# A change to a kernel

A Trainium2 kernel in raw Bass. Each change is traced through the code before it is run; then its result is given, and at the end why.

## The inputs

From the reference program:

~~~python
D_MODEL = 1024
BATCH = 1
SEQ = 512
DEPTH = 1
DEC_BATCH = 1
DEC_SEQ = 32
PAST_LEN = 128
CHUNK = 64
QBLOCK = 128
H_D = 4
DK_D = 64
DV_D = 128
H_R = 4
DK_R = 128
DV_R = 128
MIX_WIDTH = H_D * DV_D + H_R * DV_R
IN_COLS = 2 * H_D * 2 * DK_D + H_D * DV_D + 2 * H_R * DK_R + 2 * H_R * DV_R
N_MEM = 256
H_X = 4
HD_X = D_MODEL // H_X
PEER_HEADS = 8
N_KEYS = 128
N_EXPERTS = N_KEYS * N_KEYS
PEER_TOPK = 16
D_KEY = 256
PEER_BLOCK = 256
EPS = 1e-6
kernel_name = 'hybrid_diffattn_retnet_peer_stream_step'
_drawn_inputs = setup_inputs
def setup_inputs(seed: int = 0) -> dict:
    key = jax.random.key(seed)
    ks = jax.random.split(key, 32)
    nrm = lambda k, shape, s: jax.random.normal(k, shape, jnp.float32) * s
    gain = lambda k, shape: 1.0 + 0.01 * jax.random.normal(k, shape, jnp.float32)
    return {
        'x_prompt': nrm(ks[0], (BATCH, SEQ, D_MODEL), 1.0),
        'x_sample': nrm(ks[1], (DEC_BATCH, DEC_SEQ, D_MODEL), 1.0),
        'mem_prompt': nrm(ks[2], (BATCH, N_MEM, D_MODEL), 1.0),
        'cache_da_k': nrm(ks[3], (DEPTH, DEC_BATCH, PAST_LEN, H_D, 2, DK_D), 1.0),
        'cache_da_v': nrm(ks[4], (DEPTH, DEC_BATCH, PAST_LEN, H_D, DV_D), 1.0),
        'state_ret': nrm(ks[5], (DEPTH, DEC_BATCH, H_R, DK_R, DV_R), 1.0),
        'cache_mem_k': nrm(ks[6], (DEPTH, DEC_BATCH, N_MEM, H_X, HD_X), 1.0),
        'cache_mem_v': nrm(ks[7], (DEPTH, DEC_BATCH, N_MEM, H_X, HD_X), 1.0),
        'g_mix': gain(ks[8], (DEPTH, D_MODEL)),
        'w_in': nrm(ks[9], (DEPTH, D_MODEL, IN_COLS), D_MODEL ** -0.5),
        'lam_q1': nrm(ks[10], (DEPTH, DK_D), 0.1),
        'lam_k1': nrm(ks[11], (DEPTH, DK_D), 0.1),
        'lam_q2': nrm(ks[12], (DEPTH, DK_D), 0.1),
        'lam_k2': nrm(ks[13], (DEPTH, DK_D), 0.1),
        'g_da': gain(ks[14], (DEPTH, H_D, DV_D)),
        'g_ret': gain(ks[15], (DEPTH, H_R, DV_R)),
        'w_out': nrm(ks[16], (DEPTH, MIX_WIDTH, D_MODEL), MIX_WIDTH ** -0.5),
        'g_cross': gain(ks[17], (DEPTH, D_MODEL)),
        'g_mem': gain(ks[18], (DEPTH, D_MODEL)),
        'w_xq': nrm(ks[19], (DEPTH, D_MODEL, D_MODEL), D_MODEL ** -0.5),
        'w_xk': nrm(ks[20], (DEPTH, D_MODEL, D_MODEL), D_MODEL ** -0.5),
        'w_xv': nrm(ks[21], (DEPTH, D_MODEL, D_MODEL), D_MODEL ** -0.5),
        'w_xo': nrm(ks[22], (DEPTH, D_MODEL, D_MODEL), D_MODEL ** -0.5),
        'g_ffn': gain(ks[23], (DEPTH, D_MODEL)),
        'w_pq': nrm(ks[24], (DEPTH, D_MODEL, PEER_HEADS * D_KEY), D_MODEL ** -0.5),
        'peer_k1': nrm(ks[25], (DEPTH, PEER_HEADS, N_KEYS, D_KEY // 2), (D_KEY // 2) ** -0.5),
        'peer_k2': nrm(ks[26], (DEPTH, PEER_HEADS, N_KEYS, D_KEY // 2), (D_KEY // 2) ** -0.5),
        'peer_u': nrm(ks[27], (DEPTH, N_EXPERTS, D_MODEL), D_MODEL ** -0.5),
        'peer_v': nrm(ks[28], (DEPTH, N_EXPERTS, D_MODEL), PEER_HEADS ** -0.5),
        'g_final': gain(ks[29], (D_MODEL,)),
    }
def setup_inputs(seed=0):
    import zlib
    import numpy as np
    out = dict(_drawn_inputs(seed))
    spreads = {}
    factors = {'g_mix': 2.877,
     'lam_q1': 5.719,
     'g_da': 19.953,
     'g_ret': 5.601,
     'g_cross': 8.0,
     'g_mem': 5.785,
     'g_ffn': 29.264,
     'g_final': 34.167,
     'cache_da_k': 7.273,
     'cache_da_v': 8.0}
    for name, (base, spread) in spreads.items():
        noise = np.random.default_rng([zlib.crc32(name.encode()), seed]).standard_normal(out[name].shape)
        drawn = base * np.exp(spread * noise) if base else spread * noise
        out[name] = __import__('jax').numpy.asarray(drawn.astype(out[name].dtype))
    for name, factor in factors.items():
        out[name] = (out[name] * factor).astype(out[name].dtype)
    return out
~~~

## The kernel

This version passes the check below. Parts that the changes do not touch are left out, as marked.

~~~python
from contextlib import ExitStack
import numpy as np
import concourse.bass as bass
from concourse import mybir
ALU = mybir.AluOpType
ACT = mybir.ActivationFunctionType
AX_X = mybir.AxisListType.X
F32 = mybir.dt.float32
F32R = mybir.dt.float32r
BF16 = mybir.dt.bfloat16
U32 = mybir.dt.uint32
P = 128
D = 1024
C = D // P
TP, TS = 512, 32
T = TP + TS
# ... lines 17 to 56 left out
NG = TS
ND = 416
NCHUNK = ND // CTOK
ROWS3 = ND - (NT - 2) * P
PACK = P // ROWS3
SLOTS_OF = (TOPK,) * (NT - 2) + (TOPK // PACK,)
BATCH_ROW = tuple(range(ROWS3, P, NG)) + (0,)
NB = len(BATCH_ROW)
SPARSE = [(slice(max(at, ROWS3), 2 * at), NT - 2) for at in (P // 4, P // 2) if 2 * at > ROWS3] + [(slice(0, NG), NT - 1)]
U1_GROUPS = 1
EXP_HEADS = ((0, 1), (1, 2), (2, 4), (4, 6), (6, 8))
EXP_AFTER = (0, 1, 6, 12, 18)
EARLY = 2
LOW_EVERY = 4.6
ZEROS = 64
ZROW = ND * KEYS * KEYS // (ZEROS * P)
ZW = ZROW // 4
# ... lines 74 to 79 stand in the diff
KG = P // NG
STEPS = P // KG
VROWS = 4
NROWS = NB * STEPS
ROW_FROM = 14
ROW_EVERY = (KEYS - 10 - ROW_FROM) / NROWS
class Plan:
    def __init__(self, nc, start):
        self.nc, self.end, self.start_of = nc, start, {}
    def place(self, name, shape, dt=F32):
        at = -(-self.end // 32) * 32
        self.start_of[name] = at
        self.end = at + (2 if dt == BF16 else 4) * int(np.prod(shape[1:]))
        return self.nc.alloc_sbuf_tensor_at(name, shape, dt, offset=at)
class Steps:
    def __init__(self, eng, sem):
        self.eng, self.sem, self.here = eng, sem, 0
# ... lines 97 to 99 left out
    def link(self, ins):
        ins.then_inc(self.sem, 1)
        self.here += 1
        self.eng.wait_ge(self.sem, self.here)
def encoder_step(nc, d):
    with ExitStack() as whole:
        def sem(name):
            return whole.enter_context(nc.semaphore(name))
        plan = Plan(nc, nc.sbuf_base)
        xT = plan.place("xT", [P, C, T])
        sq = plan.place("sq", [P, 2, T])
        sq_sum = plan.place("sq_sum", [P, T])
        rms = plan.place("rms", [P, T])
        ident = plan.place("ident", [P, P])
        ones = plan.place("ones", [P, P])
        eps = plan.place("eps", [P, 2])
        gains = plan.place("gains", [P, 5, C])
# ... lines 117 to 123 left out
        bank = [whole.enter_context(nc.psum_tensor(f"bank{b}", [P, 512], F32)) for b in range(8)]
# ... lines 125 to 127 left out
        sq_ready, sq_used, rms_ready = sem("sq_ready"), sem("sq_used"), sem("rms_ready")
        sums_ready = sem("sums_ready")
        h_ready = sem("h_ready")
# ... lines 131 to 164 left out
        dif_ready, gexp_ready, head_ready = sem("dif_ready"), sem("gexp_ready"), sem("head_ready")
        zero_ready, zero_landed = sem("zero_ready"), sem("zero_landed")
        scattered = [sem(f"scattered{t}") for t in range(NT - 1)]
        act_stored = [sem(f"act_stored{j}") for j in range(GROUP)]
        gate_ready, odd_ready = sem("gate_ready"), sem("odd_ready")
        mixed_high, mixed_low, last_low = sem("mixed_high"), sem("mixed_low"), sem("last_low")
        wf_ready, whi_ready = sem("wf_ready"), sem("whi_ready")
        ag_landed = [sem("ag_landed0"), sem("ag_landed1")]
        gu_landed, w_made = [sem("gu_landed0"), sem("gu_landed1")], sem("w_made")
        w_ready, y_ready, y_taken = sem("w_ready"), sem("y_ready"), sem("y_taken")
        low_ready = sem("low_ready")
        diag_ready, spread_ready, xg_ready = sem("diag_ready"), sem("spread_ready"), sem("xg_ready")
        samp_ready, shuf_landed = sem("samp_ready"), sem("shuf_landed")
        sact_landed = [sem(f"sact_landed{b}") for b in range(NB)]
# ... lines 179 to 184 stand in the diff
        hs = [halves.place(n, [P, C, T], F32R) for n in ("h_hi", "h_lo")]
        us01 = [halves.place(n, [P, 2, C, P], F32R) for n in ("u_hi", "u_lo")]
        front = Plan(nc, halves.end)
        def fr(name, shape, dt=F32):
            return front.place(name, shape, dt)
        dist = fr("dist", [P, TP])
        dist_s = fr("dist_s", [P, PAST + TS])
        decay = fr("decay", [P, HEADS, P])
        cross_scale = fr("cross_scale", [P, HEADS, P])
        mixedT = fr("mixedT", [P, C, T])
        memT = fr("memT", [P, C, MEM])
        memn = fr("memn", [P, C, MEM])
        hp = fr("hp", [P, NPAR])
        qdT, kdT, qrT, krT, grT = (fr(n, [P, T]) for n in ("qdT", "kdT", "qrT", "krT", "grT"))
        vd, vr, kn = (fr(n, [P, NT, P]) for n in ("vd", "vr", "kn"))
        ck, cv, st_in = fr("ck", [P, PAST]), fr("cv", [P, P]), fr("st_in", [P, P])
        S = fr("S", [P, 2, 2, TP])
# ... lines 202 to 217 left out
        over_mem = Plan(nc, front.start_of["memT"])
        h2 = [over_mem.place("h2_hi", [P, C, T], F32R)]
        assert over_mem.end <= front.start_of["kdT"]
        over_S = Plan(nc, front.start_of["S"])
        h2.append(over_S.place("h2_lo", [P, C, T], F32R))
        assert over_S.end <= front.start_of["st"]
        assert front.end <= ZEROS_AT
        zeros = Plan(nc, ZEROS_AT).place("zeros", [P, ZW])
        first = Plan(nc, halves.end)
        us23 = [first.place(n, [P, 2, C, P], F32R) for n in ("u_hi_2", "u_lo_2")]
        us = [[us01[k][:, q] for q in range(2)] + [us23[k][:, q] for q in range(2)] for k in range(2)]
        late_at = first.end
        spare = Plan(nc, plan.start_of["wring"] + 4 * 4 * C * P)
        actb = spare.place("actb", [P, GROUP, T])
# ... lines 232 to 237 stand in the diff
        assert over_w.end <= plan.end
        hx = [hx_w[:, c] for c in range(5)] + [sq[:, 0], sq[:, 1], sq_sum[:]]
        ret = Plan(nc, late_at)
        sc = ret.place("sc", [P, PH, 2, NT, KEYS])
        scores_now = ret.place("scores_now", [P, 2, NT, KEYS])
        pk = ret.place("pk", [P, 2, 2, KEYS])
        qpT = ret.place("qpT", [P, 2, T])
        hit = ret.place("hit", [P, NT * TOPK, TOPK])
        same = ret.place("same", [P, TOPK * (PH - 1) * TOPK])
        more = ret.place("more", [P, NT - 1, TOPK])
        scr = ret.place("scr", [P, TOPK * TOPK])
        cand = ret.place("cand", [P, TOPK, TOPK])
        v16 = ret.place("v16", [P, 2, NT, TOPK])
        i16 = ret.place("i16", [P, 2, NT, TOPK], U32)
# ... lines 252 to 268 left out
        picked = Plan(nc, plan.start_of["sq"])
# ... lines 270 to 277 left out
        assert picked.end <= plan.start_of["sq_sum"]
        after_hs = Plan(nc, plan.end)
        vrow = after_hs.place("vrow", [P, VROWS, D])
        acc = after_hs.place("acc", [P, NB, D])
        assert after_hs.end <= halves.start_of["u_hi"]
        late = Plan(nc, late_at)
        w_hi = late.place("w_hi", [P, RING, TP], F32R)
        w_lo = late.place("w_lo", [P, RING, ND], F32R)
        aring = [late.place(n, [P, GROUP, ND]) for n in ("a0", "a1")]
        gring = [late.place(n, [P, GROUP, ND]) for n in ("g0", "g1")]
        wf = late.place("wf", [P, 2, ND])
        assert late.end <= late_at + 56 * 1024
        table_of_gates = d["gates"].rearrange("c p g k -> (c p g k)")
        gate_cells = table_of_gates.rearrange("(n one) -> n one", one=1)
        gate_zeros = table_of_gates.rearrange("(n p r w) -> n p r w", n=ZEROS, p=P, w=ZW)
        gate_groups = table_of_gates.rearrange("(g j p t) -> g p j t", j=GROUP, p=P, t=ND)
        over_h = Plan(nc, plan.end)
        yT = over_h.place("yT", [P, C, T])
# ... lines 296 to 301 stand in the diff
            return slice(h * HT, (h + 1) * HT)
        def tile_cols(t):
            return slice(TILES[t][0], TILES[t][0] + TILES[t][1])
        CONSTS = [(ident, "ident"), (ones, "ones"), (eps, "eps"), (gains, "gains"), (par, "par"),
                  (iota, "iota"), (lam_in, "lam"), (dist, "dist"), (decay, "decay"),
                  (cross_scale, "cross_scale")]
        NCONST = 16 * (len(CONSTS) + 1)
        NORM_MIX, NORM_MEM, NORM_CROSS, NORM_FFN, NORM_FINAL = range(5)
        H_FINAL = 2 * C
        MIXED_EARLY = [c for c in range(C) if c % HEADS < HEADS - 1]
        MIXED_LAST = [HEADS - 1, 2 * HEADS - 1]
        CROSS_EARLY, CROSS_LAST = list(range(2 * (HEADS - 1))), [2 * HEADS - 2, 2 * HEADS - 1]
        def made(i, u):
            return i * TURN + (U_FIRST + u + 1)
        def room(i, u):
# ... lines 317 to 326 left out
        def _(sp):
# ... lines 328 to 331 left out
            for q in range(4):
                sp.dma_start(xT[:, 2 * q:2 * q + 2], d["x"][:, 2 * q:2 * q + 2]).then_inc(x_landed[q], 16)
# ... lines 334 to 373 left out
            def clear(n):
                sp.dma_start(gate_zeros[n],
                             zeros[:][:, None, :].to_broadcast([P, ZROW // ZW, ZW])).then_inc(zero_landed, 16)
# ... lines 377 to 569 left out
                    for j in range(GROUP):
                        sp.wait_ge(act_stored[j], 16 + 16 * (KEYS // GROUP))
                if q:
                    sp.wait_ge(w_ready, q * GROUP + GROUP)
                    if q + 2 < WEIGHED:
                        load_acts(group_at(q + 2), (q + 1) % 2)
                    else:
                        load_group(group_at(q + 2), (q + 1) % 2)
            def reload_group(used, g, p):
                sp.wait_ge(wf_ready, used * GROUP + GROUP)
                sp.sem_inc(passed, 1)
                load_group(g, p)
            with sp.Fori(0, W0 // 2 - 1) as i:
                for r in range(2):
                    second_tiles(i * 2 + (WEIGHED + r), i * 2 + (r + 1))
# ... lines 585 to 591 stand in the diff
        @block.gpsimd
        def _(pool):
            def low(n, slot, dst, hi):
                pool.wait_ge(hi_ready, n + 1)
                pool.tensor_tensor(dst, wring[:, slot], hi.bitcast(F32), ALU.subtract).then_inc(lo_ready, 1)
            def low_block(n, raw, slot):
                low(n, raw, us[1][slot], us[0][slot])
            def low_odd(before):
                for c in range(1, C, 2):
                    pool.wait_ge(hhi_ready, C * before + c + 1)
                    pool.tensor_tensor(hs[1][:, c], mixedT[:, c], hs[0][:, c].bitcast(F32),
                                       ALU.subtract).then_inc(odd_ready, 1)
            def low_mixed(first, chunks, to):
                for k, c in enumerate(chunks):
                    pool.wait_ge(mixed_high, first + k + 1)
# ... lines 607 to 680 left out
            def gather_row(n):
                b, j = n // STEPS, n % STEPS
                if n >= VROWS:
                    pool.wait_ge(row_used, n - VROWS + 1)
# ... lines 685 to 696 left out
            for k in range(KG):
                to, src = slice(NG * k, NG * k + NG), slice(STEPS * k, STEPS * k + STEPS)
                for b, row in enumerate(BATCH_ROW):
                    rows = slice(row, row + NG)
                    pool.dma_start(eidx[to, b], eu[rows, src]).then_inc(shuf_landed, 16)
                    pool.dma_start(gk[to, b], gk_of[rows, src]).then_inc(shuf_landed, 16)
                    pool.dma_start(aidx[to, b], au[rows, src]).then_inc(shuf_landed, 16)
            pool.wait_ge(shuf_landed, 16 * KG * 3 * NB)
            pool.wait_ge(unit_done, 4 + 2 * (NPQ + KEYS))
            for n in range(VROWS):
                gather_row(n)
            for j in range(GROUP):
                pool.wait_ge(act_stored[j], 16 + 16 * (KEYS // GROUP))
            for j in range(STEPS):
                gather_activation(0, j)
            cells = [(b, j) for b in range(1, NB) for j in range(STEPS)]
            for n in range(VROWS, NROWS):
                if cells:
# ... lines 715 to 720 stand in the diff
                pe.wait_ge(sq_used, C * (k + 1) + 2)
                if k:
                    pe.wait_ge(rms_ready, k)
                if n == T:
                    pe.matmul(bank[6][:, 0:HT], ones[:], sq_sum[:, 0:HT], start=True, stop=True)
                    m = pe.matmul(bank[7][:, 0:HT], ones[:], sq_sum[:, HT:T], start=True, stop=True)
                else:
                    m = pe.matmul(bank[6][:, 0:n], ones[:], sq_sum[:, 0:n], start=True, stop=True)
                if k != NORM_FFN:
                    m.then_inc(sums_ready, 1)
            pe.sem_inc(unit_done, 4)
            pe.wait_ge(const_landed, NCONST)
            norm_sums(NORM_MIX, T)
            def passes(out, whi, wlo, xhi, xlo, first, last):
# ... lines 735 to 737 left out
            def chunk_normed(k, before, c):
                if c % 2:
                    pe.wait_ge(odd_ready, C // 2 * before + (c + 1) // 2)
                else:
                    pe.wait_ge(h_ready, C * k + c + 2)
# ... lines 743 to 836 left out
            def sums(src, ready_sem, value, done):
                pe.wait_ge(ready_sem, value)
                pe.matmul(bank[6][:, 0:HT], ones[:], src[:, 0:HT], start=True, stop=True)
                pe.matmul(bank[7][:, 0:HT], ones[:], src[:, HT:T], start=True, stop=True).then_inc(done, 1)
# ... lines 841 to 920 left out
            pe.wait_ge(h_ready, 2 * C)
# ... lines 922 to 939 left out
            MIXED_READY = {c: k + 1 for k, c in enumerate(MIXED_LAST)}
            CROSS_READY = {c: k + 3 for k, c in enumerate(CROSS_LAST)}
# ... lines 942 to 1035 left out
            def two_heads(i, first, last):
                for j in range(2):
                    for s in range(2):
                        n, outs = i * 4 + (2 * j + s), bank[2:4] if s == 0 else bank[0:2]
                        halves_ready(n + FRONT)
                        if first and j == 0 and s == 0:
                            as_split(outs, 0, C, unit_done, hs)
                            norm_sums(NORM_FFN, T)
                            for t in range(NT):
                                rows = TILES[t][1]
                                m = pe.matmul(bank[7][0:rows, HT + t:HT + t + 1], sq_sum[:, tile_cols(t)],
                                              ones[:, 0:1], start=True, stop=True)
# ... lines 1048 to 1112 left out
            pe.wait_ge(row_used, (NB - 1) * STEPS)
            for c in range(C):
                for b in range(NB - 1):
                    pe.matmul(bank[c][:, ND + b * NG:ND + (b + 1) * NG], acc[:, b, c * P:(c + 1) * P], fold[:],
                              start=False, stop=False)
            second_products(last, 0)
            second_products(last, 1)
            second_ready(KEYS - 2)
            second_ready(KEYS - 1)
            for b in range(C):
                weighed(b, 2, False)
                weighed(b, 3, True).then_inc(y_ready, 1)
            pe.wait_ge(y_taken, 1)
            pe.wait_ge(row_used, NROWS)
            for c in range(C):
                m = pe.matmul(bank[0][:, c * NG:(c + 1) * NG], acc[:, NB - 1, c * P:(c + 1) * P], fold[:],
                              start=True, stop=True)
            m.then_inc(ys_ready, 1)
            pe.wait_ge(sq_used, C * (NORM_FINAL + 1) + 2)
            pe.wait_ge(rms_ready, NORM_FINAL)
# ... lines 1133 to 1145 stand in the diff
            def squares(chunk, src, n, parity):
                act.wait_ge(sq_used, chunk + 1)
                act.activation(sq[:, parity, 0:n], src, ACT.Square).then_inc(sq_ready, 1)
            def roots(k, n):
                if k == NORM_FFN:
                    act.wait_ge(xq_ready, HEADS)
                elif k:
                    act.wait_ge(h_ready, C * k)
                act.wait_ge(sums_ready, k + 1)
                a = None
                for h in range(2 if n == T else 1):
                    w = min(n, HT)
                    a = act.activation(rms[:, h * HT:h * HT + w], bank[6 + h][:, 0:w], ACT.Sqrt, scale=1.0 / D,
                                       bias=eps[:, 0:1])
                a.then_inc(rms_ready, 1)
            def split_high(slot, landed, dst_slot):
                act.wait_ge(w_landed[slot], landed)
                act.activation(us[0][dst_slot], wring[:, slot], ACT.Copy).then_inc(hi_ready, 1)
# ... lines 1164 to 1168 left out
            def high_halves(k):
                for c in range(C):
                    act.wait_ge(hc_ready, C * k + c + 1)
                    act.activation(hs[0][:, c], mixedT[:, c], ACT.Copy).then_inc(hhi_ready, 1)
            def high_mixed(c, to=hs):
                act.activation(to[0][:, c], mixedT[:, c], ACT.Copy).then_inc(mixed_high, 1)
            def output_highs(k, taken, done, blocks, to):
                for m in range(C):
# ... lines 1177 to 1180 left out
                    act.activation(to[0][:, m], xT[:, m], ACT.Copy, scale=gains[:, k, m:m + 1]).then_inc(xh_ready, 1)
                    squares(C * k + m, xT[:, m], T, m % 2)
# ... lines 1183 to 1186 left out
            for c in range(C):
                if c % 2 == 0:
                    act.wait_ge(x_landed[c // 2], 16)
                squares(C * NORM_MIX + c, xT[:, c], T, c % 2)
                if c == 0:
                    act.activation(table, table, ACT.Sqrt)
# ... lines 1193 to 1199 left out
            def unit(n, dst, src, fn=ACT.Copy, scale=1.0):
                act.wait_ge(in_done, n)
                act.activation(dst, src, fn, scale=scale).then_inc(in_taken, 1)
            def unit_T(n, dst, fn=ACT.Copy, scale=1.0, first=0):
                for h in range(2):
                    unit(n + h, dst[:, half(h)], bank[(first + h) % 2][:, 0:HT], fn, scale)
# ... lines 1206 to 1208 left out
            def mixer_turn(i, last):
                def exps(t):
# ... lines 1211 to 1213 left out
                    for m in range(2):
                        s = S[0:rows, t % 2, m, 0:keys]
                        a = act.activation(s, s, ACT.Exp, scale=DK ** -0.5, bias=nmx[0:rows, t % 2, m:m + 1],
                                           accum_out=rs[0:rows, t % 2, m:m + 1])
                    a.then_inc(e_ready, 1)
                def turned(t):
                    rows = TILES[t][1]
                    act.wait_ge(at_ready, i * NT + (t + 1))
                    if t < 4:
                        a = act.activation(aT[:, 0:(t + 1) * P], bank[4][:, 0:(t + 1) * P], ACT.Copy)
                    else:
                        act.activation(aT[:, 0:rows], bank[4][:, 0:rows], ACT.Copy)
                        a = act.activation(aT[0:TS, P:P + rows], bank[4][0:TS, P:P + rows], ACT.Copy)
# ... lines 1227 to 1234 left out
                unit_T(made(i, U_KR), krT, scale=P ** -0.5, first=U_KR)
# ... lines 1236 to 1270 left out
                act.activation(kn[:, 0:4].rearrange("p t n -> p (t n)"), bank[0][:], ACT.Copy,
                               scale=hp[:, TAIL:TAIL + 1])
                act.activation(kn[0:TS, 4], bank[1][0:TS, 0:P], ACT.Copy,
                               scale=hp[0:TS, TAIL_S:TAIL_S + 1]).then_inc(in_taken, 2)
                act.activation(grT[:], grT[:], ACT.Silu).then_inc(gate_ready, 1)
                act.activation(table, eps[:, 0:1], ACT.Sqrt)
# ... lines 1277 to 1283 left out
                act.activation(rmo[:, 0:HT], bank[6][:, 0:HT], ACT.Sqrt, scale=1.0 / (P * sc2), bias=eps[:, 1:2])
                act.activation(rmo[:, HT:T], bank[7][:, 0:HT], ACT.Sqrt, scale=1.0 / (P * sc2),
                               bias=eps[:, 1:2]).then_inc(drms_ready, 1)
                act.wait_ge(ro_ready, i + 1)
                act.activation(ro[:, 0:TP], bank[2][:], ACT.Copy)
                act.activation(ro[:, TP:T], bank[3][:, 0:TS], ACT.Copy).then_inc(ro_copied, 1)
# ... lines 1290 to 1303 left out
                act.activation(rmo[:, 0:HT], bank[6][:, 0:HT], ACT.Sqrt, scale=1.0 / P, bias=eps[:, 0:1])
                act.activation(rmo[:, HT:T], bank[7][:, 0:HT], ACT.Sqrt, scale=1.0 / P,
                               bias=eps[:, 0:1]).then_inc(drms_ready, 1)
                if not last:
                    act.wait_ge(vd_stored, i * 32 + 64)
                    unit_rows(made(i, U_VDT), vd)
                    act.activation(table, eps[:, 0:1], ACT.Exp)
# ... lines 1311 to 1330 left out
            def query_unit(turn, k, first=False):
# ... lines 1332 to 1334 left out
                act.activation(xq_next[b][:, half(h)], out[:, 0:HT], ACT.Copy).then_inc(x_taken, 1)
            def block_after(turn, b):
                split_high(XQ + b, turn * 16 + 16 * (HEADS + 2), b)
            def cross_head(i, last):
                def xexp(t):
                    rows = TILES[t][1]
                    act.wait_ge(xmax_ready, i * NT + (t + 1))
                    act.activation(E[0:rows, t % 2], bank[2 + t % 2][0:rows, 0:MEM], ACT.Exp,
                                   scale=(D // HEADS) ** -0.5, bias=xn[0:rows, t % 2:t % 2 + 1],
                                   accum_out=xr[0:rows, t % 2:t % 2 + 1]).then_inc(xe_ready, 1)
                def xturned(t):
                    rows = TILES[t][1]
                    act.wait_ge(xt_ready, i * NT + (t + 1))
                    act.activation(eT[:].rearrange("p (k n) -> p k n", k=2)[:, :, 0:rows],
                                   bank[4][:, 0:2 * P].rearrange("p (k n) -> p k n", k=2)[:, :, 0:rows],
                                   ACT.Copy).then_inc(xt_taken, 1)
# ... lines 1351 to 1368 left out
            for k in range(4):
# ... lines 1370 to 1372 left out
                if k == 1:
                    roots(NORM_CROSS, T)
                    act.activation(table, eps[:, 0:1], ACT.Exp)
# ... lines 1376 to 1383 left out
            def high(free, slot, landed, dst):
                act.wait_ge(w_landed[slot], landed)
                act.wait_ge(unit_done, free)
                act.activation(dst, wring[:, slot], ACT.Copy).then_inc(hi_ready, 1)
# ... lines 1388 to 1391 left out
            def two_heads(i, first, last):
                for j in range(2):
                    for s in range(2):
                        b = 2 * j + s
                        high(i * 8 + (2 * b + 4), (b + 1) % 4, i * 16 + 16 * (PQ_TURN[(b + 1) % 4] + (b == 3)), us[0][(b + 1) % 2])
                        if last and b == 3:
                            act.wait_ge(hx_ready, C)
                            for c in range(C - 1):
                                act.wait_ge(chunk_free, c + 1)
                                act.activation(hs[0][:, c], hx[c], ACT.Copy).then_inc(xh_ready, 1)
                        for h in range(2):
                            act.wait_ge(unit_done, i * 8 + (4 + 2 * b + h + 1))
                            act.activation(qpT[:, s, half(h)], bank[(2 * b + h + 2) % 4][:, 0:HT],
                                           ACT.Copy).then_inc(unit_taken, 1)
                        if first and b == 0:
                            roots(NORM_FFN, T)
                            for rows, t in ((slice(0, P), slice(0, NT - 1)), (slice(0, TS), slice(NT - 1, NT))):
                                a = act.activation(rcol[rows, t], bank[7][rows, HT + t.start:HT + t.stop], ACT.Sqrt,
                                                   scale=1.0 / D, bias=eps[rows, 0:1])
                            a.then_inc(rcol_ready, 1)
                        if last and b == 3:
                            act.activation(hs[0][:, C - 1], hx[C - 1], ACT.Copy).then_inc(xh_ready, 1)
# ... lines 1414 to 1417 left out
                    for t in range(NT - 1):
                        for s in range(2):
                            act.activation(mine[:, s, t], bank[4 + s][:, t * P:(t + 1) * P], ACT.Copy,
                                           scale=rcol[:, t:t + 1])
                    act.activation(mine[0:TS, :, 4], bank[6][0:TS, 0:2 * P].rearrange("p (s n) -> p s n", s=2),
                                   ACT.Copy, scale=rcol[0:TS, NT - 1:NT]).then_inc(sc_taken, 1)
# ... lines 1424 to 1454 left out
            def w_high(x, s, p):
                act.wait_ge(wf_ready, x + (1 - WEIGHED * GROUP))
                act.activation(w_hi[:, s, 0:ND], wf[:, p], ACT.Copy).then_inc(whi_ready, 1)
            def w_high_made(x):
# ... lines 1459 to 1464 left out
                act.activation(w_hi[:, j, 0:ND], src, ACT.Copy).then_inc(whi_ready, 1)
# ... lines 1466 to 1469 left out
            act.activation(w_hi[:, 0, ND:TP], iota[:, 0:TP - ND], ACT.Copy, scale=0.0)
# ... lines 1471 to 1479 left out
                    else:
                        w_high(x, x % GROUP, x % 2)
            with act.Fori(0, W0 - 1) as i:
                for j in range(GROUP):
                    next_high(i + (KEYS // GROUP + WEIGHED), j)
                    w_high(i * GROUP + (WEIGHED * GROUP + j + 2), (j + 2) % RING, j % 2)
            next_high(2 * KEYS // GROUP - 1, 0)
            for j in range(2):
                w_high(KEYS - 2 + j, 2 + j, j)
            act.activation(table, eps[:, 0:1], ACT.Sqrt)
            for c in range(C):
                act.wait_ge(y_taken, c + 1)
                squares(C * NORM_FINAL + c, xT[:, c, 0:TP], TP, c % 2)
            act.wait_ge(xs_added, 1)
# ... lines 1494 to 1505 stand in the diff
            def add_squares(chunk, n, parity):
                dve.wait_ge(sq_ready, chunk + 1)
                dve.tensor_tensor(sq_sum[:, 0:n], sq_sum[:, 0:n], sq[:, parity, 0:n], ALU.add).then_inc(sq_used, 1)
                dve.wait_ge(sq_used, chunk + 3)
            def no_squares():
                step.link(dve.memset(sq_sum[:], 0))
            def normed(k, src, dst, n):
                dve.wait_ge(rms_ready, k + 1)
                step.link(dve.reciprocal(rms[:, 0:n], rms[:, 0:n]))
                for c in range(C):
                    dve.scalar_tensor_tensor(out=dst[:, c], in0=src[:, c], scalar=gains[:, k, c:c + 1],
                                             in1=rms[:, 0:n], op0=ALU.mult, op1=ALU.mult).then_inc(h_ready, 1)
                if k != NORM_FINAL:
                    no_squares()
            def normed_halves(k, before):
                dve.wait_ge(rms_ready, k + 1)
                step.link(dve.reciprocal(rms[:], rms[:]))
                def low_half(c):
                    dve.wait_ge(hhi_ready, C * before + c + 1)
                    dve.tensor_tensor(hs[1][:, c], mixedT[:, c], hs[0][:, c].bitcast(F32),
                                      ALU.subtract).then_inc(h_ready, 2)
                for c in range(C):
                    if c >= 2 and c % 2 == 0:
                        low_half(c - 2)
                    dve.scalar_tensor_tensor(out=mixedT[:, c], in0=xT[:, c], scalar=gains[:, k, c:c + 1],
                                             in1=rms[:], op0=ALU.mult, op1=ALU.mult).then_inc(hc_ready, 1)
# ... lines 1532 to 1541 left out
            dve.sem_inc(sq_used, 2)
# ... lines 1543 to 1546 left out
            for m in range(2):
                a = dve.tensor_tensor_reduce(out=lam_in[:, 2 * m], in0=lam_in[:, 2 * m], in1=lam_in[:, 2 * m + 1],
                                             scale=1.0, scalar=0.0, op0=ALU.mult, op1=ALU.add,
# ... lines 1550 to 1554 left out
            step.link(dve.tensor_scalar(lam[:, 0:1], lam[:, 0:1], -LAM_INIT, None, ALU.add))
# ... lines 1556 to 1559 left out
            def mixer_turn(i, last):
# ... lines 1561 to 1563 left out
                def biased(t):
# ... lines 1565 to 1568 left out
                    for m in range(2):
                        a = dve.scalar_tensor_tensor(out=S[0:rows, t % 2, m, 0:keys], in0=far,
                                                     scalar=hp[0:rows, SLOPE8:SLOPE8 + 1],
                                                     in1=bank[2 + m][0:rows, 0:keys], op0=ALU.mult, op1=ALU.add)
                    a.then_inc(s_taken, 1)
                    dve.wait_ge(s_taken, i * NT + (t + 2))
                    step.link(dve.tensor_reduce(mx[0:rows, t % 2], S[0:rows, t % 2, :, 0:keys], AX_X, ALU.max))
                    dve.tensor_scalar(nmx[0:rows, t % 2], mx[0:rows, t % 2], -DK ** -0.5, None,
                                      ALU.mult).then_inc(max_ready, 1)
                def combined(t):
# ... lines 1579 to 1582 left out
                    step.link(dve.reciprocal(r, rs[0:rows, t % 2]))
# ... lines 1584 to 1586 left out
                    dve.scalar_tensor_tensor(out=s0, in0=s1, scalar=r[:, 1:2], in1=s0, op0=ALU.mult,
                                             op1=ALU.add).then_inc(a_ready, 1)
# ... lines 1589 to 1600 left out
                dve.tensor_tensor(qs[:, 0:TP].rearrange("p (c n) -> p c n", c=4),
                                  qrT[:, 0:TP].rearrange("p (c n) -> p c n", c=4),
                                  cross_scale[:, i][:, None, :].to_broadcast([P, 4, P]), ALU.mult)
                dve.tensor_tensor(qs[:, TP:T], qrT[:, TP:T], cross_scale[:, i, 0:TS], ALU.mult)
                dve.wait_ge(inner_ready, i + 1)
                dve.tensor_tensor(im[:, 0:TP].rearrange("p (c n) -> p c n", c=4),
                                  bank[2][:].rearrange("p (c n) -> p c n", c=4),
                                  decay[:, i][:, None, :].to_broadcast([P, 4, P]), ALU.mult)
# ... lines 1609 to 1615 left out
                for t in range(1, 4):
                    step.link(dve.scalar_tensor_tensor(out=st[:, t], in0=st[:, t - 1],
                                                       scalar=hp[:, GAMMA_L:GAMMA_L + 1],
                                                       in1=bank[4][:, t * P:(t + 1) * P], op0=ALU.mult, op1=ALU.add))
                dve.scalar_tensor_tensor(out=st[:, 4], in0=st_in[:], scalar=hp[:, GAMMA_LS:GAMMA_LS + 1],
                                         in1=bank[7][:, 0:P], op0=ALU.mult, op1=ALU.add).then_inc(st_ready, 1)
                dve.wait_ge(drms_ready, i * 2 + 2)
                step.link(dve.reciprocal(rmo[:], rmo[:]))
# ... lines 1624 to 1626 left out
                for h in range(2):
                    a = dve.scalar_tensor_tensor(out=ro[:, half(h)], in0=bank[6 + h][:, 0:HT], scalar=-1.0 / P,
                                                 in1=ro[:, half(h)], op0=ALU.mult, op1=ALU.add)
# ... lines 1630 to 1633 left out
                step.link(dve.reciprocal(rmo[:], rmo[:]))
# ... lines 1635 to 1643 left out
            def low_of_x(k, highs, c, to):
                dve.wait_ge(xh_ready, highs + c + 1)
                dve.scalar_tensor_tensor(out=to[1][:, c], in0=xT[:, c], scalar=gains[:, k, c:c + 1],
                                         in1=to[0][:, c].bitcast(F32), op0=ALU.mult,
                                         op1=ALU.subtract).then_inc(xl_ready, 1)
            def residual(k, done, taken, highs, to):
                for b in range(C):
                    for h in range(2):
                        dve.wait_ge(done, 2 * b + h + 1)
                        x = xT[:, b, half(h)]
                        dve.tensor_tensor(x, bank[h][:, 0:HT], x, ALU.add).then_inc(taken, 1)
# ... lines 1655 to 1657 left out
            def inverse_rms(k):
                dve.wait_ge(rms_ready, k + 1)
                step.link(dve.reciprocal(rms[:], rms[:]))
# ... lines 1661 to 1663 left out
            def queries(turn):
                dve.wait_ge(x_taken, turn * 4 + 4 + 2)
                dve.tensor_tensor(xqT[:, 0], qrT[:], rms[:], ALU.mult)
                dve.tensor_tensor(xqT[:, 1], krT[:], rms[:], ALU.mult).then_inc(xq_ready, 1)
            queries(0)
            def cross_head(i, last):
                step.restart()
                def xmax(t):
                    rows = TILES[t][1]
                    dve.wait_ge(xs_ready, i * NT + (t + 1))
                    step.link(dve.tensor_reduce(xm[0:rows, t % 2:t % 2 + 1], bank[2 + t % 2][0:rows, 0:MEM],
                                                AX_X, ALU.max))
                    dve.tensor_scalar(xn[0:rows, t % 2:t % 2 + 1], xm[0:rows, t % 2:t % 2 + 1],
                                      -(D // HEADS) ** -0.5, None, ALU.mult).then_inc(xmax_ready, 1)
                def xnorm(t):
# ... lines 1679 to 1681 left out
                    step.link(dve.reciprocal(r, r))
# ... lines 1683 to 1703 left out
            for k, c in enumerate(CROSS_LAST):
# ... lines 1705 to 1710 left out
            dve.reciprocal(rcol[:, 0:NT - 1], rcol[:, 0:NT - 1])
            dve.reciprocal(rcol[0:TS, NT - 1:NT], rcol[0:TS, NT - 1:NT]).then_inc(rcol_ready, 1)
            for c in range(C):
                dve.scalar_tensor_tensor(out=hx[c], in0=xT[:, c], scalar=gains[:, NORM_FFN, c:c + 1], in1=rms[:],
# ... lines 1715 to 1717 left out
            def top16(vals, idx, src, spare):
                step.link(dve.max(vals[:, 0:8], src))
                step.link(dve.max_index(idx[:, 0:8], vals[:, 0:8], src))
                step.link(dve.match_replace(spare, vals[:, 0:8], src, FLOOR))
                step.link(dve.max(vals[:, 8:16], spare))
                step.link(dve.max_index(idx[:, 8:16], vals[:, 8:16], spare))
            step.link(dve.tensor_tensor_reduce(out=scr[:, 0:P], in0=ident[:], in1=iota[:], scale=1.0, scalar=0.0,
                                               op0=ALU.mult, op1=ALU.add, accum_out=number[:]))
            for t in range(NT):
                step.link(dve.tensor_scalar(tokf[:, t:t + 1], number[:], float(t * P), None, ALU.add))
# ... lines 1728 to 1737 left out
            def top_head(p):
# ... lines 1739 to 1746 left out
                for t in range(NT):
                    rows = TILES[t][1]
                    step.link(dve.tensor_tensor(cand[0:rows],
                                                v16[0:rows, 0, t][:, :, None].to_broadcast([rows, TOPK, TOPK]),
                                                v16[0:rows, 1, t][:, None, :].to_broadcast([rows, TOPK, TOPK]),
                                                ALU.add))
# ... lines 1753 to 1757 left out
                dve.tensor_tensor(gexp[:, p], c16[:], c16[:, :, 0:1].to_broadcast([P, NT, TOPK]), ALU.subtract)
# ... lines 1759 to 1762 left out
                for s in range(2):
                    step.link(dve.tensor_tensor(hit[:], rankf[:, s][:, :, None].to_broadcast([P, NT * TOPK, TOPK]),
                                                iota[:, 0:TOPK][:, None, :].to_broadcast([P, NT * TOPK, TOPK]),
                                                ALU.is_equal))
                    h4 = hit[:].rearrange("p (t k) a -> p t k a", t=NT)
                    step.link(dve.tensor_tensor(h4, h4, keyf[:, s][:, :, None, :].to_broadcast([P, NT, TOPK, TOPK]),
                                                ALU.mult))
                    step.link(dve.tensor_reduce(picks[:, s], hit[:], AX_X, ALU.add))
                    yield 4.6
                step.link(dve.scalar_tensor_tensor(out=cell[:, p].rearrange("p t k -> p (t k)"), in0=picks[:, 0],
                                                   scalar=float(KEYS), in1=picks[:, 1], op0=ALU.mult, op1=ALU.add))
                step.link(dve.scalar_tensor_tensor(out=at[:], in0=cell[:, p], scalar=float(ND),
                                                   in1=tokf[:][:, :, None].to_broadcast([P, NT, TOPK]),
                                                   op0=ALU.mult, op1=ALU.add))
                step.link(dve.tensor_copy(gidx[:, p], at[:]))
                yield 0.8
            def gates_of(unit):
                dve.wait_ge(gexp_ready, unit + 1)
                mine, n = slice(*EXP_HEADS[unit]), EXP_HEADS[unit][1] - EXP_HEADS[unit][0]
                step.link(dve.tensor_reduce(gsum[:, 0:n], gexp[:, mine], AX_X, ALU.add))
                step.link(dve.reciprocal(gsum[:, 0:n], gsum[:, 0:n]))
                step.link(dve.tensor_tensor(gate[:, mine].rearrange("p h t k -> p (h t) k"),
                                            gexp[:, mine].rearrange("p h t k -> p (h t) k"),
                                            gsum[:, 0:n].rearrange("p h t -> p (h t)")[:, :, None].to_broadcast(
                                                [P, n * NT, TOPK]), ALU.mult))
                yield 1.1
                for p in range(*EXP_HEADS[unit]):
                    if not p:
                        step.link(dve.tensor_copy(total[:, p], gate[:, p, 0:NT - 1]))
                    else:
                        shape = [P, TOPK, p, TOPK]
                        pairs = same[:, 0:TOPK * p * TOPK].rearrange("p (s h k) -> p s h k", s=TOPK, h=p)
                        for t in range(NT - 1):
                            step.link(dve.tensor_tensor(pairs, cell[:, p, t][:, :, None, None].to_broadcast(shape),
                                                        cell[:, 0:p, t][:, None].to_broadcast(shape), ALU.is_equal))
                            step.link(dve.tensor_tensor(pairs, pairs, gate[:, 0:p, t][:, None].to_broadcast(shape),
                                                        ALU.mult))
                            step.link(dve.tensor_reduce(more[:, t], pairs.rearrange("p s h k -> p s (h k)"), AX_X,
                                                        ALU.add))
                            yield 3 * (0.27 * p + 0.1)
                        step.link(dve.tensor_tensor(total[:, p], gate[:, p, 0:NT - 1], more[:], ALU.add))
# ... lines 1804 to 1809 left out
            for p in range(PH):
                step.restart()
                for n, cost in enumerate(top_head(p)):
# ... lines 1813 to 1828 left out
            for rows, t in SPARSE:
# ... lines 1830 to 1832 left out
                step.link(dve.tensor_scalar(ef, ef, float(T), float(t * P), ALU.mult, ALU.add))
                step.link(dve.tensor_scalar(ef, ef, number[rows], None, ALU.add))
                step.link(dve.tensor_copy(au[rows], ef))
            dve.tensor_reduce(fold[:], ident[:].rearrange("p (k t) -> p t k", t=NG), AX_X, ALU.add)
# ... lines 1837 to 1878 left out
            def add_row(n):
# ... lines 1880 to 1883 left out
                if n:
                    dve.wait_ge(row_used, n)
                if j == 0:
                    dve.tensor_scalar(acc[:, b], vrow[:, q], sact[:, b, 0:1], None, ALU.mult).then_inc(row_used, 1)
                else:
                    dve.scalar_tensor_tensor(out=acc[:, b], in0=vrow[:, q], scalar=sact[:, b, j:j + 1], in1=acc[:, b],
                                             op0=ALU.mult, op1=ALU.add).then_inc(row_used, 1)
            step.restart()
            rows = 0
            for x in range(KEYS):
                weights_of(x)
                while rows < NROWS and ROW_FROM + rows * ROW_EVERY <= x:
                    add_row(rows)
                    rows += 1
            assert rows == NROWS
# ... lines 1899 to 1920 stand in the diff
    import concourse.bacc as _bacc
    from concourse.bass_utils import run_bass_kernel_spmd as _run
    a = {k: np.asarray(v) for k, v in inputs.items()}
    def chunked(w):
        k, n = w.shape
        return w.reshape(k // P, P, n // P, P).transpose(2, 1, 0, 3)
    def features(x):
        return x.T.reshape(-1, P, x.shape[0]).transpose(1, 0, 2)
    x = np.concatenate([a["x_prompt"][0], a["x_sample"][0]], 0)
    w_in = a["w_in"][0].reshape(C, P, NB_IN, HEADS, P).transpose(3, 2, 1, 0, 4)
    w_x = np.stack([chunked(a[n][0]).reshape(HEADS, 2, P, C, P) for n in ("w_xk", "w_xv", "w_xq")], 1)
    host = {
        "x": features(x),
        "mem": features(a["mem_prompt"][0]),
        "gains": np.stack([g.reshape(C, P).T for g in (a["g_mix"][0], a["g_mem"][0], a["g_cross"][0],
# ... lines 1936 to 1967 left out
    host.update({
        "ident": np.eye(P), "ones": np.ones((P, P)), "iota": np.broadcast_to(r, (P, P)),
        "eps": np.broadcast_to([EPS, EPS / (1.0 - LAM_INIT) ** 2], (P, 2)),
# ... lines 1971 to 1993 left out
    y = o["y"].transpose(2, 1, 0).reshape(T, D)
# ... lines 1995 to 2001 left out
~~~

## The check

Each version is built for the chip and then run in the instruction-level simulator with its race detector on. The run must end, and the outputs must be finite and agree with the reference within bounds. A version can fail by a data race, a semaphore race, a deadlock, NaN or inf, wrong values, a read of memory that it has not written, or a refusal by the build. The simulator fills memory that was never written with NaN and refuses most reads of bytes that still belong to an earlier tile.

## Change 1, to the kernel above

~~~diff
--- before.py
+++ after.py
@@ -74,6 +74,8 @@
 ZEROS_AT = (229368 - 4 * ZW) // 32 * 32
 NPQ = 2 * PH
 RING = 4
+SUM_POOLED = C // 2
+OUT_POOLED = (C - 1,)
 WEIGHED = 4
 W0 = KEYS // GROUP - WEIGHED
 POOL_TILES = U1_GROUPS * GROUP
@@ -179,6 +181,8 @@
         packed = sem("packed")
         row_landed = [sem(f"row_landed{p}") for p in range(VROWS)]
         row_used = sem("row_used")
+        spread_copied, xgp_ready, sf_ready, ys_made, y_pooled = (
+            sem("spread_copied"), sem("xgp_ready"), sem("sf_ready"), sem("ys_made"), sem("y_pooled"))
         ys_ready, xs_added, sqs_ready, sums_s_ready, rms_s_ready = (
             sem("ys_ready"), sem("xs_added"), sem("sqs_ready"), sem("sums_s_ready"), sem("rms_s_ready"))
         halves = Plan(nc, plan.end)
@@ -232,6 +236,7 @@
         fold = spare.place("fold", [P, NG])
         sq_s = spare.place("sq_s", [P, C, NG])
         rms4 = spare.place("rms4", [P, TP // P])
+        sf = spare.place("sf", [P, NG])
         assert spare.end <= plan.end
         over_w = Plan(nc, plan.start_of["wring"] + 4 * 4 * C * P)
         hx_w = over_w.place("hx_w", [P, 5, T])
@@ -296,6 +301,8 @@
         over_h.end = max(over_h.end, after_hs.start_of["acc"])
         diag = over_h.place("diag", [P, TP // P, P])
         xg = over_h.place("xg", [P, C, NG])
+        spread = over_h.place("spread", [P, TP])
+        xgp = over_h.place("xgp", [P, len(OUT_POOLED), TP])
         assert over_h.end <= after_hs.start_of["acc"] + 4 * (NB - 1) * D
         block = whole.enter_context(nc.Block())
         def half(h):
@@ -585,7 +592,11 @@
                     reload_group(i * 2 + r, i * 2 + (r + 2), (r + 1) % 2)
             second_tiles(last - 1, W0 - 1)
             for c in range(0, C, 2):
-                sp.wait_ge(h_ready, H_FINAL + c + 2)
+                sp.wait_ge(h_ready, H_FINAL + min(c + 2, OUT_POOLED[0]))
+                if c + 1 in OUT_POOLED:
+                    sp.wait_ge(y_pooled, len(OUT_POOLED))
+                if c == 0:
+                    sp.wait_ge(ys_made, 1)
                 sp.dma_start(d["y"][:, c:c + 2], yT[:, c:c + 2]).then_inc(out_stored, 16)
             sp.wait_ge(out_stored, 16 * C // 2)
             results_stored(sp)
@@ -715,6 +726,21 @@
                     gather_activation(*cells.pop(0))
                 gather_row(n)
             assert not cells
+            for c in range(SUM_POOLED):
+                pool.wait_ge(sq_ready, C * NORM_FINAL + c + 1)
+                if c:
+                    pool.wait_ge(sq_used, C * NORM_FINAL + c + 2)
+                else:
+                    pool.wait_ge(row_used, NROWS)
+                pool.tensor_tensor(sq_sum[:, 0:TP], sq_sum[:, 0:TP], sq[:, c % 2, 0:TP], ALU.add).then_inc(sq_used, 1)
+            pool.wait_ge(rms_s_ready, 2)
+            pool.wait_ge(xg_ready, 1)
+            pool.tensor_tensor(yT[:, :, TP:T], xg[:], rms[:, TP:T][:, None, :].to_broadcast([P, C, NG]),
+                               ALU.mult).then_inc(ys_made, 1)
+            pool.wait_ge(spread_copied, 1)
+            pool.wait_ge(xgp_ready, 1)
+            for n, c in enumerate(OUT_POOLED):
+                pool.tensor_tensor(yT[:, c, 0:TP], xgp[:, n], spread[:], ALU.mult).then_inc(y_pooled, 1)
         @block.tensor
         def _(pe):
             def norm_sums(k, n):
@@ -1133,13 +1159,14 @@
             for t in range(TP // P):
                 m = pe.matmul(bank[6][:, t:t + 1], sq_sum[:, t * P:(t + 1) * P], ones[:, 0:1], start=True, stop=True)
             m.then_inc(sums_ready, 1)
-            pe.wait_ge(sqs_ready, 1)
-            for c in range(C):
-                m = pe.matmul(bank[1][:, 0:NG], ones[:], sq_s[:, c], start=c == 0, stop=c == C - 1)
-            m.then_inc(sums_s_ready, 1)
+            pe.wait_ge(sf_ready, 1)
+            pe.matmul(bank[1][:, 0:NG], ones[:], sf[:], start=True, stop=True).then_inc(sums_s_ready, 1)
             for t in range(TP // P):
                 pe.wait_ge(diag_ready, t + 1)
                 m = pe.matmul(bank[7][:, t * P:(t + 1) * P], ones[:], diag[:, t], start=True, stop=True)
+            m.then_inc(spread_ready, 1)
+            for t in range(TP // P):
+                m = pe.matmul(bank[5][:, t * P:(t + 1) * P], ones[:], diag[:, t], start=True, stop=True)
             m.then_inc(spread_ready, 1)
         @block.scalar
         def _(act):
@@ -1494,12 +1521,17 @@
             act.activation(sq_s[:], xT[:, :, TP:T], ACT.Square).then_inc(sqs_ready, 1)
             act.wait_ge(sums_ready, NORM_FINAL + 1)
             act.activation(rms4[:], bank[6][:, 0:TP // P], ACT.Sqrt, scale=1.0 / D, bias=eps[:, 0:1]).then_inc(rms_ready, 1)
+            act.wait_ge(sums_s_ready, 1)
+            act.activation(rms[:, TP:T], bank[1][:, 0:NG], ACT.Sqrt, scale=1.0 / D,
+                           bias=eps[:, 0:1]).then_inc(rms_s_ready, 1)
             for c in range(C):
                 a = act.activation(xg[:, c], xT[:, c, TP:T], ACT.Copy, scale=gains[:, NORM_FINAL, c:c + 1])
             a.then_inc(xg_ready, 1)
-            act.wait_ge(sums_s_ready, 1)
-            act.activation(rms[:, TP:T], bank[1][:, 0:NG], ACT.Sqrt, scale=1.0 / D,
-                           bias=eps[:, 0:1]).then_inc(rms_s_ready, 1)
+            for n, c in enumerate(OUT_POOLED):
+                a = act.activation(xgp[:, n], xT[:, c, 0:TP], ACT.Copy, scale=gains[:, NORM_FINAL, c:c + 1])
+            a.then_inc(xgp_ready, 1)
+            act.wait_ge(spread_ready, 2)
+            act.activation(spread[:], bank[5][:, 0:TP], ACT.Copy).then_inc(spread_copied, 1)
         @block.vector
         def _(dve):
             step = Steps(dve, vec)
@@ -1899,22 +1931,23 @@
             for b in range(C):
                 dve.wait_ge(y_ready, b + 1)
                 dve.tensor_tensor(xT[:, b, 0:TP], bank[b][:, 0:TP], xT[:, b, 0:TP], ALU.add).then_inc(y_taken, 1)
-                if b:
+                if b > SUM_POOLED:
+                    dve.wait_ge(sq_used, C * NORM_FINAL + b + 1)
                     add_squares(C * NORM_FINAL + b - 1, TP, (b - 1) % 2)
             add_squares(C * NORM_FINAL + C - 1, TP, (C - 1) % 2)
             dve.wait_ge(ys_ready, 1)
             dve.tensor_tensor(xT[:, :, TP:T], bank[0][:, 0:C * NG].rearrange("p (c t) -> p c t", c=C),
                               xT[:, :, TP:T], ALU.add).then_inc(xs_added, 1)
+            dve.wait_ge(sqs_ready, 1)
+            dve.tensor_reduce(sf[:], sq_s[:].rearrange("p c t -> p t c"), AX_X, ALU.add).then_inc(sf_ready, 1)
             dve.wait_ge(rms_ready, NORM_FINAL + 1)
             step.link(dve.reciprocal(rms4[:], rms4[:]))
             for t in range(TP // P):
                 dve.tensor_scalar(diag[:, t], ident[:], rms4[:, t:t + 1], None, ALU.mult).then_inc(diag_ready, 1)
             dve.wait_ge(rms_s_ready, 1)
-            step.link(dve.reciprocal(rms[:, TP:T], rms[:, TP:T]))
-            dve.wait_ge(xg_ready, 1)
-            step.link(dve.tensor_tensor(yT[:, :, TP:T], xg[:], rms[:, TP:T][:, None, :].to_broadcast([P, C, NG]), ALU.mult))
+            dve.reciprocal(rms[:, TP:T], rms[:, TP:T]).then_inc(rms_s_ready, 1)
             dve.wait_ge(spread_ready, 1)
-            for c in range(C):
+            for c in range(OUT_POOLED[0]):
                 dve.scalar_tensor_tensor(out=yT[:, c, 0:TP], in0=xT[:, c, 0:TP], scalar=gains[:, NORM_FINAL, c:c + 1],
                                          in1=bank[7][:, 0:TP], op0=ALU.mult, op1=ALU.mult).then_inc(h_ready, 1)
 def kernel(**inputs):
~~~

### Trace

1. The hunks in order.
- Constants: `SUM_POOLED` = 4, `OUT_POOLED` = (7,).
- Semaphores `spread_copied`, `xgp_ready`, `sf_ready`, `ys_made`, `y_pooled`.
- `sf` [128, 32] in `spare`.
- `spread` [128, 512] and `xgp` [128, 1, 512] in `over_h`.
- SP: the waits before the four `y` stores.
- Pool: four adds into `sq_sum`, the `yT[:, :, TP:T]` product, the `yT[:, 7, 0:TP]` product.
- PE: one matmul on `sf` into `bank[1]`; four matmuls into `bank[5]`; second `spread_ready`.
- ACT: the `rms[:, TP:T]` root moves up; it writes `xgp` and `spread`.
- DVE: adds chunks 4 to 7 only, writes `sf`, increments `rms_s_ready`, writes `yT` chunks 0 to 6.

2. Space. Does the `over_h` assert hold? TOPK and CTOK are not printed; NT = 5 (four prompt tiles and tile 4). ROWS3 = 416 − 384 = 32, BATCH_ROW = (32, 64, 96, 0), NB = 4. From `plan.end`, `acc` starts at 4·4·1024 = 16384, so the limit is 16384 + 12288 = 28672. `yT` takes 8·544·4 = 17408. `diag` ends at 19456, `xg` at 20480, `spread` at 22528, `xgp` at 24576, which is 4096 under the limit. `sf` adds 128 bytes to `spare`, whose total cannot be formed.

3. Aliasing. Relative to `acc`, `spread` covers bytes 4096 to 6144 and `xgp` 6144 to 8192, all of `acc[:, 1]`. PE reads `acc[:, 1]` in the fold matmuls, before `weighed(...).then_inc(y_ready, 1)`. The Trainium skill (PSUM — Partial Sum Buffer) states that matmuls start and complete in program order. The chain is `y_ready`, the DVE add, `y_taken`, then `act.wait_ge(y_taken, c + 1)`, ahead of both ACT writes. DVE's own writes of `acc[:, 1]` precede `pe.wait_ge(row_used, (NB - 1) * STEPS)`. `acc[:, 3]` starts at 12288 and is untouched.

4. The count on `sq_used`. It starts at 2, and four norms add 32, so it is 34 on entry. ACT chunk 32+c waits `sq_used` ≥ 33+c; `sq_ready` becomes 33+c after it.
- Pool c=0: `sq_ready` ≥ 33, `row_used` ≥ NROWS = 4·32 = 128; adds; 35.
- Pool c=1: `sq_ready` ≥ 34, `sq_used` ≥ 35; 36. c=2 waits 36, gives 37. c=3 waits 37, gives 38.
- DVE b=5: waits 32+5+1 = 38, adds chunk 36, gives 39, waits 39. b=6 waits 39, chunk 37, 40. b=7 waits 40, chunk 38, 41. The trailing call adds chunk 39, gives 42, waits 42.
- PE waits 8·5+2 = 42, which matches.

Can different increments meet one wait? Pool c=0 is ordered by `row_used` ≥ NROWS, and each later incrementer first waits for its predecessor's value, so the order 35 to 42 is unique. ACT chunk 34 (parity 0) waits 35, the pool read of chunk 32. Chunk 37 waits 38, the pool read of chunk 35. Both `sq` slots are protected.

5. Who zeroes `sq_sum` before pool c=0? `hx[7]` is `sq_sum`, so a `no_squares()` must follow its use. That call lies in lines left out. The printed tail from `step.restart()` onward has none, so it precedes the printed `add_row` loop, and `step.link` makes DVE wait for the memset. The last `add_row` increments `row_used` to 128, and `pool.wait_ge(row_used, NROWS)` orders the pool's first add after it.

6. Is there a cycle? The pool needs squares, which need `y_taken` c+1. DVE gives `y_taken` 1 to 6 before its first new wait (38 at b=5). The pool needs only chunks 32 to 35, so `y_taken` ≤ 4, and `row_used` = 128, which DVE reaches before the loop. `y_ready` needs `row_used` ≥ 96 and the pool's gathers, issued earlier. In the tail the chain is `xs_added`, `sq_s` (`sqs_ready`), `sf_ready`, the `bank[1]` matmul, `sums_s_ready`. ACT meanwhile waits `sums_ready` ≥ 5, which PE gives before `pe.wait_ge(sf_ready, 1)`. DVE writes `sf` before waiting `rms_ready` ≥ 5, then `diag`, then waits `rms_s_ready` ≥ 1. PE runs `bank[7]` and `bank[5]` after `diag_ready`. ACT's last wait, `spread_ready` ≥ 2, feeds only the pool. Every wait has a producer that does not depend on it.

7. `sf`. DVE reads `sq_s` after `sqs_ready`, as a [128, 32, 8] view with dim 0 unchanged, and reduces over c. PE reads after `sf_ready`. The ones-matmul then sums over partitions, the same total as the eight accumulated matmuls. `sf` lies in the `wring` bytes right after `rms4`. The printed users of these bytes, `wring` and `hx_w`, belong to phases that precede `y_ready`, on which the write depends; lines left out may hold later users. The removed `pe.wait_ge(sqs_ready, 1)` guarded only the `sq_s` read. DVE's read of `bank[1]` (b=1) is covered by the wait for 42.

8. `rms_s_ready`. ACT gives 1, DVE waits 1, and the reciprocal gives 2. The order is fixed. The pool waits 2 and `xg_ready` ≥ 1 before reading `rms[:, TP:T]` and `xg`. The dropped `step.link` guarded DVE's own later read of `rms[:, TP:T]`, which left with it. The remaining DVE loop reads `xT`, `gains` and `bank[7]`.

9. PSUM. Can PE write `bank[5]` while DVE reads it? DVE's b=5 read increments `y_taken` to 6, ACT chunk 37 waits for it, and its add feeds the 42 that PE waits for. ACT reads `bank[5]` after `spread_ready` ≥ 2. DVE reads `bank[7]` after 1, while PE writes `bank[5]`, a different bank. Each matmul has `start=True` on disjoint columns; `first_mm` clears bits and leaves data, and nothing accumulates. Both `spread_ready` increments sit on in-order matmuls. ACT's `bank[1]` read overlaps only PE writes to banks 7 and 5.

10. Pool operands and neighbours. All are fp32 in SBUF (`sq_sum`, `sq`, `xg`, `rms`, `xgp`, `spread`, `yT`), none in PSUM. The Trainium skill (GPSIMD Engine Reference) warns that consecutive pool instructions are no barrier. The adds are chained by `sq_used` waits. The two products write disjoint columns of `yT` and do not read each other. `yT` covers `vrow` and the first 1024 bytes of `acc[:, 0]`. The gathers into `vrow` and their readers finish before `row_used` = 128, which the pool has waited for, and PE's `acc[:, 0]` reads precede `y_ready`. ACT reads `xT[:, 7, 0:TP]` after `y_taken` ≥ 8. The values are x·gain·(1/rms), as before.

11. Stores, with H_FINAL = 16. DVE now increments 7 times, from 16 to 23. This base agrees with the old last wait of 16+6+2 = 24 after eight increments. c=0 waits 18 and `ys_made`; c=2 waits 20; c=4 waits 22; c=6 waits 16+min(8, 7) = 23 and `y_pooled` ≥ 1. The old cover for the sample columns, the `step.link` ahead of the DVE loop, is replaced by `ys_made`. That wait blocks the SP sequencer before all four stores are issued.

12. Weighing. No certain fault appeared. What stays open is the `spare` assert with 128 more bytes, and the place of the unseen memset. The riskiest new access is the pool's first add into `sq_sum` after DVE's memset, closed by `pool.wait_ge(row_used, NROWS)`. The hand-over back to DVE is closed by `dve.wait_ge(sq_used, C * NORM_FINAL + b + 1)` at 38. The version is expected to pass.

Verdict before the run: it passes the check (chance of passing: 82 in 100).

### Result

The version passed the check. It also gave the right result on a Trainium2 chip.

## Why change 1 passed

A near version failed with a data race:

~~~text
PsumBankConflict: PSUM bank conflict (core 0): Activation READ(bank7) and the earlier DVE READ(bank7) both use PSUM bank 7, partitions 0-31, and nothing orders them: the earlier instruction is DVE instruction #2065 and engine Activation is only synchronized with DVE instructions through #2058.
[cut]
~~~

From that version to this one:

~~~diff
--- before.py
+++ after.py
@@ -76,5 +76,5 @@
 RING = 4
 SUM_POOLED = C // 2
-OUT_POOLED = (6, 7)
+OUT_POOLED = (C - 1,)
 WEIGHED = 4
 W0 = KEYS // GROUP - WEIGHED
@@ -593,7 +593,6 @@
             second_tiles(last - 1, W0 - 1)
             for c in range(0, C, 2):
-                if c < OUT_POOLED[0]:
-                    sp.wait_ge(h_ready, H_FINAL + c + 2)
-                else:
+                sp.wait_ge(h_ready, H_FINAL + min(c + 2, OUT_POOLED[0]))
+                if c + 1 in OUT_POOLED:
                     sp.wait_ge(y_pooled, len(OUT_POOLED))
                 if c == 0:
@@ -1167,4 +1166,7 @@
                 m = pe.matmul(bank[7][:, t * P:(t + 1) * P], ones[:], diag[:, t], start=True, stop=True)
             m.then_inc(spread_ready, 1)
+            for t in range(TP // P):
+                m = pe.matmul(bank[5][:, t * P:(t + 1) * P], ones[:], diag[:, t], start=True, stop=True)
+            m.then_inc(spread_ready, 1)
         @block.scalar
         def _(act):
@@ -1529,6 +1531,6 @@
                 a = act.activation(xgp[:, n], xT[:, c, 0:TP], ACT.Copy, scale=gains[:, NORM_FINAL, c:c + 1])
             a.then_inc(xgp_ready, 1)
-            act.wait_ge(spread_ready, 1)
-            act.activation(spread[:], bank[7][:, 0:TP], ACT.Copy).then_inc(spread_copied, 1)
+            act.wait_ge(spread_ready, 2)
+            act.activation(spread[:], bank[5][:, 0:TP], ACT.Copy).then_inc(spread_copied, 1)
         @block.vector
         def _(dve):
~~~

The weakest place is the new ACT copy that fills `spread` for the pool, which cannot read PSUM. The deciding rule is in the Trainium skill (PSUM — Partial Sum Buffer): two engines on one bank and quadrant at the same time collide, read against read included. The message applies the same rule.

In the near version ACT ran `act.wait_ge(spread_ready, 1)` and then copied `bank[7][:, 0:TP]`. DVE waits for the same `spread_ready` value and reads `in1=bank[7][:, 0:TP]` in its output loop. Both waits order a reader after PE, and neither orders the readers against each other. The message names an Activation read and a DVE read of bank 7; DVE instruction #2065 belongs to that loop: ACT is ordered behind the `diag` writes through `spread_ready`, and after them only that loop reads `bank[7]` on DVE. By the skill page such an overlap raises an error on trn2 and spoils the reads; no chip run of the near version is shown.

The passing version repeats the four matmuls into `bank[5]`, and ACT copies from there after `act.wait_ge(spread_ready, 2)`. In this tail DVE alone reads `bank[7]`, as in the kernel before the change. PE's overwrite of `bank[5]` is safe: DVE's read at b = 5 raises `y_taken` to 6, the square of chunk 37 waits for that, and PE waits for `sq_used` to reach 42.

The trace in hindsight. Step 9 decided it: ACT reads `bank[5]` after the second `spread_ready`, DVE reads `bank[7]` after the first. It set DVE's read against PE's write, not against ACT's read, which is the pair the near version broke, and step 12 ranked the `sq_sum` add as riskier. The counts 34 to 42, 24576 against 28672 bytes, and 18, 20, 22, 23 recount correctly.

Left-out lines carried NT = 5 and the `spare` total (step 2), the place of `no_squares()` (step 5), any unprinted users of the `sf` bytes (step 7) and the inferred `h_ready` base of 16 (step 11). The pass settles these: the assert held, and no race or wrong value appeared.

To carry over. When a change gives a PSUM result a second reader on another engine, check the two readers against each other by bank and quadrant. A shared wait on the producer's semaphore does not order them; a separate bank or a wait between them does.
